# A change to a kernel

A Trainium2 kernel in Tile. Each change is traced through the code before it is run; then its result is given, and at the end why.

## The inputs

From the reference program:

~~~python
D_MODEL = 2048
BATCH = 1
SEQ = 512
DEPTH = 1
MIX_WIDTH = D_MODEL
MLA_WIDTH = D_MODEL // 2
HGRN_WIDTH = MIX_WIDTH - MLA_WIDTH
MLA_HEADS = 8
MLA_V_DIM = MLA_WIDTH // MLA_HEADS
MLA_NOPE_DIM = 128
MLA_ROPE_DIM = 64
MLA_Q_RANK = D_MODEL // 4
MLA_KV_RANK = D_MODEL // 8
ROPE_BASE = 10000.0
Q_BLOCK = 128
HGRN_HEADS = 8
HGRN_KEY_DIM = 128
HGRN_VAL_DIM = HGRN_WIDTH // HGRN_HEADS
HGRN_QK_WIDTH = HGRN_HEADS * HGRN_KEY_DIM
HGRN_CHUNK = 64
D_FF = 4 * D_MODEL
NORM_EPS = 1e-6
N_MOD = 6
IN_WIDTH = MLA_Q_RANK + MLA_KV_RANK + MLA_ROPE_DIM + 3 * HGRN_QK_WIDTH + 2 * HGRN_WIDTH
kernel_name = "hymba_mla_hgrn2_adaln_encoder_layer"
_drawn_inputs = setup_inputs
def setup_inputs(seed: int = 0) -> dict:
    key = jax.random.key(seed)
    ks = jax.random.split(key, 24)
    f32 = jnp.float32
    def nrm(k, shape, fan_in, s=1.0):
        return jax.random.normal(k, shape, f32) * (s * fan_in ** -0.5)
    def gain(k, shape):
        return 1.0 + 0.05 * jax.random.normal(k, shape, f32)
    offs = jax.random.randint(ks[2], (BATCH, 1), 0, 1024, dtype=jnp.int32)
    positions = (jnp.arange(SEQ, dtype=jnp.int32)[None, :] + offs).astype(jnp.int32)
    return {
        "x": jax.random.normal(ks[0], (BATCH, SEQ, D_MODEL), f32),
        "c": jax.random.normal(ks[1], (BATCH, D_MODEL), f32),
        "positions": positions,
        "w_mod": nrm(ks[3], (DEPTH, D_MODEL, N_MOD * D_MODEL), D_MODEL, 0.5),
        "b_mod": 0.01 * jax.random.normal(ks[4], (DEPTH, N_MOD * D_MODEL), f32),
        "pre_mix_g": gain(ks[5], (DEPTH, D_MODEL)),
        "post_mix_g": gain(ks[6], (DEPTH, D_MODEL)),
        "pre_mlp_g": gain(ks[7], (DEPTH, D_MODEL)),
        "post_mlp_g": gain(ks[8], (DEPTH, D_MODEL)),
        "w_in": nrm(ks[9], (DEPTH, D_MODEL, IN_WIDTH), D_MODEL),
        "q_norm_g": gain(ks[10], (DEPTH, MLA_Q_RANK)),
        "kv_norm_g": gain(ks[11], (DEPTH, MLA_KV_RANK)),
        "w_uq": nrm(ks[12], (DEPTH, MLA_Q_RANK, MLA_HEADS * (MLA_NOPE_DIM + MLA_ROPE_DIM)), MLA_Q_RANK),
        "w_ukv": nrm(ks[13], (DEPTH, MLA_KV_RANK, MLA_HEADS * (MLA_NOPE_DIM + MLA_V_DIM)), MLA_KV_RANK),
        "hgrn_norm_g": gain(ks[14], (DEPTH, HGRN_VAL_DIM)),
        "hgrn_lb_logits_fwd": 0.1 * jax.random.normal(ks[15], (DEPTH + 1, HGRN_QK_WIDTH), f32),
        "hgrn_lb_logits_bwd": 0.1 * jax.random.normal(ks[16], (DEPTH + 1, HGRN_QK_WIDTH), f32),
        "w_out": nrm(ks[17], (DEPTH, MIX_WIDTH, D_MODEL), MIX_WIDTH),
        "w_up": nrm(ks[18], (DEPTH, D_MODEL, D_FF), D_MODEL),
        "w_down": nrm(ks[19], (DEPTH, D_FF, D_MODEL), D_FF),
    }
def setup_inputs(seed=0):
    import zlib
    import numpy as np
    out = dict(_drawn_inputs(seed))
    spreads = {}
    factors = {'b_mod': 3.315,
     'post_mix_g': 3.703,
     'pre_mlp_g': 3.606,
     'post_mlp_g': 3.915,
     'q_norm_g': 8.0,
     'kv_norm_g': 8.0,
     'hgrn_norm_g': 17.537,
     'hgrn_lb_logits_fwd': 3.898,
     'hgrn_lb_logits_bwd': 4.306}
    for name, (base, spread) in spreads.items():
        noise = np.random.default_rng([zlib.crc32(name.encode()), seed]).standard_normal(out[name].shape)
        drawn = base * np.exp(spread * noise) if base else spread * noise
        out[name] = __import__('jax').numpy.asarray(drawn.astype(out[name].dtype))
    for name, factor in factors.items():
        out[name] = (out[name] * factor).astype(out[name].dtype)
    return out
~~~

## The kernel

This version passes the check below. Parts that the changes do not touch are left out, as marked.

~~~python
from contextlib import ExitStack
import numpy as np
import concourse.bass as bass
import concourse.tile as tile
from concourse import mybir
from concourse.masks import make_identity
from concourse._compat import with_exitstack
F32 = mybir.dt.float32
F32R = mybir.dt.float32r
I32 = mybir.dt.int32
U32 = mybir.dt.uint32
AF = mybir.ActivationFunctionType
ALU = mybir.AluOpType
AX = mybir.AxisListType
PSUM = bass.MemoryType.PSUM
DRAM = bass.MemoryType.DRAM
P = 128
S = 512
NT = S // P
D = 2048
KD = D // P
FF = 8192
HEADS = 8
EPS = 1e-6
O_Q, O_KV, O_HQ, O_FF, O_FB, O_HI, O_HG = 0, 512, 832, 1856, 2880, 3904, 4928
SM_SCALE = 192.0 ** -0.5
LEVELS = [1, 2, 4, 8, 16, 32, 64]
MAGIC = 12582912.0
PRI = 4000
def _pieces(value, n):
    out, rest = [], np.float64(value)
    for _ in range(n):
        p = np.array([rest], np.float32)
        p.view(np.uint32)[:] &= np.uint32(0xFFFFF000)
        out.append(float(p[0]))
        rest = rest - np.float64(p[0])
    return out
@with_exitstack
def encoder_layer(ctx: ExitStack, tc: tile.TileContext, a, out):
    nc = tc.nc
    def pool(name, bufs=1, **kw):
        return tc.tile_pool(name=name, bufs=bufs, reuse_waits="tile", **kw)
    def ap(t, off, dims):
        return bass.AP(t.tensor, t.offset + off, [list(t.ap[0])] + [list(d) for d in dims])
    const = ctx.enter_context(pool("const"))
    stream = ctx.enter_context(pool("stream", 3))
    small = ctx.enter_context(pool("small", 2))
    banks = {}
    def psum(n_mm, n_sd):
        if banks:
            banks["ctx"].close()
        banks["ctx"] = ExitStack()
        banks["mm"] = banks["ctx"].enter_context(pool("mm", n_mm, space=PSUM))
        banks["sd"] = banks["ctx"].enter_context(pool("sd", n_sd, space=PSUM))
# ... lines 55 to 58 left out
    w_mod, w_in, w_uq, w_ukv = a["w_mod"][0], a["w_in"][0], a["w_uq"][0], a["w_ukv"][0]
    w_out, w_up, w_down = a["w_out"][0], a["w_up"][0], a["w_down"][0]
    x2_d = dram.tile([S, D], F32, name="x2_d")
    def mmt(name):
        return banks["mm"].tile([P, 512], F32, tag="mm", name=name)
    def sdt(name):
        return banks["sd"].tile([P, 512], F32, tag="sd", name=name)
    ident = const.tile([P, P], F32, name="ident")
    make_identity(nc, ident)
    ones = const.tile([P, P], F32, name="ones")
    nc.vector.memset(ones, 1.0)
    eps = const.tile([P, 1], F32, name="eps")
    nc.vector.memset(eps, EPS)
    cols = const.tile([P, 112], F32, name="cols")
    cols2 = const.tile([P, 38], F32, name="cols2")
    cond = const.tile([P, KD], F32, name="cond")
    lbA = const.tile([P, 16], F32, name="lbA")
    lbN = const.tile([P, 16], F32, name="lbN")
    lbB = const.tile([P, 16], F32, name="lbB")
    hgb = const.tile([P, P], F32, name="hgb")
    cosT = const.tile([P, NT, 64], F32, name="cosT")
    sinT = const.tile([P, NT, 64], F32, name="sinT")
    hs = const.tile([P, KD], F32, name="hs")
    hb = const.tile([P, KD], F32, name="hb")
    hs2 = const.tile([P, KD], F32, name="hs2")
    hb2 = const.tile([P, KD], F32, name="hb2")
    def rows(v, lo, hi):
        return v[0, lo * P:hi * P].rearrange("(r p) -> r p", p=P)
    with pool("setup") as sp:
        st1 = sp.tile([112, P], F32, name="st1")
        st2 = sp.tile([38, P], F32, name="st2")
        with tc.high_priority(offset=20000):
# ... lines 91 to 100 left out
        ps = sdt("ps_st1")
        nc.tensor.transpose(ps[:, :112], st1, ident[:112, :112])
        nc.vector.tensor_copy(cols, ps[:, :112])
        ps = sdt("ps_st2")
        nc.tensor.transpose(ps[:, :38], st2, ident[:38, :38])
        nc.vector.tensor_copy(cols2, ps[:, :38])
        th = sp.tile([P, KD], F32, name="cth")
        nc.scalar.activation(th, cols[:, 0:16], AF.Tanh, scale=0.5)
        nc.vector.scalar_tensor_tensor(cond, th, 1.0, cols[:, 0:16], ALU.add, ALU.mult)
        nc.vector.tensor_scalar(cond, cond, 0.5, None, ALU.mult)
        lb = sp.tile([P, 16], F32, name="lb")
        mx = sp.tile([P, 16], F32, name="lmx")
        e0 = sp.tile([P, 16], F32, name="le0")
        e1 = sp.tile([P, 16], F32, name="le1")
        for d in range(2):
            l0 = cols2[:, 6 + 16 * d:14 + 16 * d]
            l1 = cols2[:, 14 + 16 * d:22 + 16 * d]
            o = slice(8 * d, 8 * d + 8)
            nc.vector.tensor_tensor(mx[:, o], l0, l1, ALU.max)
            nc.vector.tensor_tensor(e0[:, o], l0, mx[:, o], ALU.subtract)
            nc.vector.tensor_tensor(e1[:, o], l1, mx[:, o], ALU.subtract)
        nc.scalar.activation(e0, e0, AF.Exp)
        nc.scalar.activation(e1, e1, AF.Exp)
        nc.vector.tensor_tensor(e1, e1, e0, ALU.add)
        nc.vector.reciprocal(e1, e1)
        nc.vector.tensor_tensor(lb, e0, e1, ALU.mult)
        nc.vector.tensor_scalar(lbA, lb, -0.5, 0.5, ALU.mult, ALU.add)
        nc.vector.tensor_scalar(lbN, lb, 0.5, -0.5, ALU.mult, ALU.add)
        nc.vector.tensor_scalar(lbB, lb, 0.5, 0.5, ALU.mult, ALU.add)
        nc.vector.tensor_scalar(hgb, hgb, 0.5, None, ALU.mult)
    g_mix, g_mlp = cols[:, 16:32], cols[:, 32:48]
    b_sa, b_ca, b_sm, b_cm = cols[:, 48:64], cols[:, 64:80], cols[:, 80:96], cols[:, 96:112]
    gq, gkv = cols2[:, 0:4], cols2[:, 4:6]
    def rope_tables(sp):
        posi = sp.tile([P, NT], I32, name="posi")
        nc.scalar.dma_start(posi, a["positions"][0].rearrange("(t p) -> p t", p=P), allow_slow_non_contiguous=True)
        ifq = sp.tile([P, 32], F32, name="ifq")
        nc.scalar.dma_start(ifq, a["inv_freq"][0:1, :].partition_broadcast(P)[:, 0, :])
        posf = sp.tile([P, NT], F32, name="posf")
        nc.vector.tensor_copy(posf, posi)
        ang = sp.tile([P, NT, 32], F32, name="ang")
        nh = sp.tile([P, NT, 32], F32, name="nh")
        nl = sp.tile([P, NT, 32], F32, name="nl")
        for t in range(NT):
            nc.vector.tensor_scalar(ang[:, t, :], ifq, posf[:, t:t + 1], None, ALU.mult)
        inv2pi = float(np.float32(1.0 / (2.0 * np.pi)))
        nc.vector.tensor_scalar(nl, ang, inv2pi, MAGIC, ALU.mult, ALU.add)
        nc.vector.tensor_scalar(nl, nl, MAGIC, None, ALU.subtract)
        nc.vector.tensor_scalar(nh, nl, 1.0 / 2048.0, MAGIC, ALU.mult, ALU.add)
        nc.vector.tensor_scalar(nh, nh, MAGIC, 2048.0, ALU.subtract, ALU.mult)
        nc.vector.tensor_tensor(nl, nl, nh, ALU.subtract)
        for c in _pieces(2.0 * np.pi, 4):
            nc.vector.scalar_tensor_tensor(ang, nh, -c, ang, ALU.mult, ALU.add)
            nc.vector.scalar_tensor_tensor(ang, nl, -c, ang, ALU.mult, ALU.add)
        pi_lo = float(np.nextafter(np.float32(np.pi), np.float32(0)))
        nc.vector.tensor_scalar(ang, ang, pi_lo, -pi_lo, ALU.min, ALU.max)
        s1 = sp.tile([P, NT, 32], F32, name="s1")
        nc.scalar.activation(s1, ang, AF.Sin)
        sh = sp.tile([P, NT, 32], F32, name="shalf")
# ... lines 160 to 165 left out
    def load(pieces, nk, w, own=None):
        raw = own() if own else stream.tile([P, 1024], F32, tag="raw", name="raw", bufs=4)
        v = raw[:, :nk * w].rearrange("p (k n) -> p k n", k=nk)
        off = 0
        for src, n in pieces:
            nc.sync.dma_start(v[:, :, off:off + n], src)
            off += n
        return raw, v
    def split(raw, n):
        H = stream.tile([P, 1024], F32R, tag="wH", name="wH")
        nc.scalar.copy(H[:, :n], raw[:, :n])
        L = stream.tile([P, 1024], F32R, tag="wL", name="wL", bufs=2)
        nc.vector.tensor_tensor(L[:, :n], raw[:, :n], H[:, :n].bitcast(F32), ALU.subtract)
        return H, L
    def wslice(w, k0, nk, c0, n):
        return w[k0 * P:(k0 + nk) * P, c0:c0 + n].rearrange("(k p) n -> p k n", p=P)
    def chunk(pieces, nk, w):
        with tc.high_priority(offset=PRI):
            raw, _ = load(pieces, nk, w)
            H, L = split(raw, nk * w)
        return [t[:, :nk * w].rearrange("p (k n) -> p k n", k=nk) for t in (H, L)]
    def mm3(o, s_h, s_l, m_h, m_l, first, last):
        nc.tensor.matmul(o, s_h, m_h, start=first, stop=False)
        nc.tensor.matmul(o, s_h, m_l, start=False, stop=False)
        nc.tensor.matmul(o, s_l, m_h, start=False, stop=last)
    def hl(h_out, l_out, src):
        nc.scalar.copy(h_out, src)
        nc.vector.tensor_tensor(l_out, src, h_out.bitcast(F32), ALU.subtract)
    def rstd(r, ss, n):
        nc.scalar.activation(r, ss, AF.Sqrt, bias=eps[:, 0:1], scale=1.0 / n)
        nc.vector.reciprocal(r, r)
    def interleave(units, n):
        for _ in range(n):
            if units:
                units.pop(0)()
    def mod_block(col, fin, on_pe=False, w=512, own=None, pri=PRI):
        st = {}
        nk = 1024 // w
        def step(c):
            def run():
                with tc.high_priority(offset=pri):
                    _, v = load([(wslice(w_mod, nk * c, nk, col, w), w)], nk, w, own)
                    for k in range(nk):
                        kt = nk * c + k
                        if on_pe:
                            if kt == 0:
                                st["ps"] = sdt("modps")
                            nc.tensor.matmul(st["ps"][0:1, :w], cond[:, kt:kt + 1], v[:, k, :],
                                             start=(kt == 0), stop=(kt == KD - 1))
                        elif kt == 0:
                            st["acc"] = small.tile([P, 512], F32, tag="modacc", name="modacc")
                            nc.vector.tensor_scalar(st["acc"][:, :w], v[:, k, :], cond[:, 0:1], None, ALU.mult)
                        else:
                            nc.vector.scalar_tensor_tensor(st["acc"][:, :w], v[:, k, :], cond[:, kt:kt + 1],
                                                           st["acc"][:, :w], ALU.mult, ALU.add)
            return run
        def end():
            with tc.high_priority(offset=pri):
                if on_pe:
                    row = small.tile([P, 512], F32, tag="modacc", name="modrow")
                    nc.scalar.copy(row[0:1, :w], st["ps"][0:1, :w])
                    fin(row[0:1, :w], ones[0:1, :])
                else:
                    fin(st["acc"][:, :w], ones)
        return [step(c) for c in range(KD // nk)] + [end]
    def to_cols(dst, b):
        def fin(acc, one):
            ps = sdt("modc")
            n = dst.shape[-1]
            for j in range(n):
                nc.tensor.matmul(ps[:, j:j + 1], acc[:, j * P:(j + 1) * P], one[:, 0:1], start=True, stop=True)
            nc.vector.tensor_tensor(dst, ps[:, 0:n], b, ALU.add)
        return fin
    def to_scale(dst, b, g):
        def fin(acc, one):
            to_cols(dst, b)(acc, one)
            nc.vector.scalar_tensor_tensor(dst, dst, 1.0, g, ALU.add, ALU.mult)
        return fin
    def to_row(dst, col, gv, gcol):
        def fin(acc, one):
            bb = gp.tile([P, 512], F32, tag="modb", name="modb", bufs=1)
            nc.sync.dma_start(bb, a["b_mod"][0:1, col:col + 512].partition_broadcast(P)[:, 0, :])
            gb = gp.tile([P, 512], F32, tag="modg", name="modg", bufs=1)
            nc.sync.dma_start(gb, gv[0:1, gcol:gcol + 512].partition_broadcast(P)[:, 0, :])
            ps = sdt("modr")
            nc.tensor.matmul(ps, one, acc, start=True, stop=True)
            nc.vector.tensor_tensor(dst, ps, bb, ALU.add)
            nc.vector.tensor_tensor(dst, dst, gb, ALU.mult)
        return fin
    def blk(t, i):
        return t[:, 4 * i:4 * i + 4]
    with ExitStack() as ph:
        hp = ph.enter_context(pool("hp"))
        hH = hp.tile([P, KD, S], F32R, name="hH")
        hL = hp.tile([P, KD, S], F32R, name="hL")
        hg = ph.enter_context(pool("hg"))
        masks = hg.tile([P, len(LEVELS), P], U32, name="masks")
        nc.sync.dma_start(masks, a["masks"].rearrange("l s t -> s l t"))
        gt_t = {}
        def q_tile():
            return hg.tile([P, S], F32, tag="q", name="q", bufs=2)
        def z_tile():
            return hg.tile([P, 2, S], F32, tag="z", name="z", bufs=2)
        def v_tile():
            return hg.tile([P, NT, 256], F32, tag="v", name="v", bufs=2)
        def gate_finish(t, g):
            th = hg.tile([P, S], F32, tag="q", name="gth", bufs=2)
            nc.scalar.activation(th, g[:, t, :], AF.Tanh, scale=0.5)
            nc.vector.scalar_tensor_tensor(g[:, t, :], th, 1.0, g[:, t, :], ALU.add, ALU.mult)
            gv = g[:, t, :].rearrange("p (h e) -> p h e", h=4)
            nc.vector.tensor_tensor(gv, gv, hgb[:, None, :].broadcast_to([P, 4, P]), ALU.mult)
        def pair_pieces(kind, p, k0, nk):
            o1, o2 = (O_HQ, O_FF) if kind == "qf" else (O_FB, O_HI)
            return [(wslice(w_in, k0, nk, o1 + 256 * p, 256), 256), (wslice(w_in, k0, nk, o2 + 256 * p, 256), 256)]
        def group_pieces(gid, k0, nk):
            kind, p = gid
            if kind == "hg":
                return [(wslice(w_in, k0, nk, O_HG + 512 * p, 512), 512)], 512
            if kind == "ql":
                return [(wslice(w_in, k0, nk, O_Q, 512), 512)], 512
            if kind == "kv":
                return [(wslice(w_in, k0, nk, O_KV, 320), 320)], 320
            return pair_pieces(kind, p, k0, nk), 512
        def bank_mms(gid, n, o, kt, H, L, k, first, last):
            kind = gid[0]
            if kind in ("hg", "ql", "kv"):
                w = 320 if kind == "kv" else 512
                ts_ = slice(n * P, (n + 1) * P)
                mm3(o[:, :w], hH[:, kt, ts_], hL[:, kt, ts_], H[:, k, :], L[:, k, :], first, last)
            elif kind == "qf" or n < 2:
                ns = slice(n * P, (n + 1) * P)
                mm3(o, H[:, k, ns], L[:, k, ns], hH[:, kt, :], hL[:, kt, :], first, last)
            else:
                for t in (2 * n - 4, 2 * n - 3):
                    ts_ = slice(t * P, (t + 1) * P)
                    ov = o[:, (t % 2) * 256:(t % 2) * 256 + 256]
                    mm3(ov, hH[:, kt, ts_], hL[:, kt, ts_], H[:, k, 256:512], L[:, k, 256:512],
                        first and t % 2 == 0, last and t % 2 == 1)
        def group_mms(gid, pss, kt, H, L, k, first, last):
            for n in range(4):
                bank_mms(gid, n, pss[n], kt, H, L, k, first, last)
        def run_block(gid, k0, k1, units, per):
            pss = [mmt(f"g{gid[0]}{gid[1]}_{n}") for n in range(4)]
            for kt in range(k0, k1, 2):
                pcs, w = group_pieces(gid, kt, 2)
                H, L = chunk(pcs, 2, w)
                interleave(units, per)
                for n in range(4):
                    for k in range(2):
                        bank_mms(gid, n, pss[n], kt + k, H, L, k, kt + k == k0, kt + k == k1 - 1)
            return pss
        def start_block(gid, k0, k1, units, per, tiles):
            hl_ = []
            for kt in range(k0, k1, 2):
                pcs, w = group_pieces(gid, kt, 2)
                hl_.append(chunk(pcs, 2, w))
                interleave(units, per)
            for n, d in enumerate(acc_dst(gid, tiles)):
                ps = mmt(f"s{gid[0]}_{n}")
                for kt in range(k0, k1):
                    H, L = hl_[(kt - k0) // 2]
                    bank_mms(gid, n, ps, kt, H, L, kt % 2, kt == k0, kt == k1 - 1)
                with tc.high_priority(offset=PRI):
                    if k0 == 0:
                        nc.scalar.copy(d, ps)
                    else:
                        nc.vector.tensor_tensor(d, d, ps, ALU.add)
        def acc_dst(gid, tiles):
            kind = gid[0]
            if kind == "hg":
                return [tiles[gid][:, t, :] for t in range(NT)]
            if kind == "qf":
                q0, q1, z0, z1 = tiles[gid]
                return [q0, q1, z0[:, 0, :], z1[:, 0, :]]
            z0, z1, v = tiles[gid]
            return [z0[:, 1, :], z1[:, 1, :], v[:, 0:2, :].rearrange("p a b -> p (a b)"),
                    v[:, 2:4, :].rearrange("p a b -> p (a b)")]
        def evac_direct(gid, pss, tiles):
            d = acc_dst(gid, tiles)
            ctx_ = tc.high_priority(offset=PRI)
            ctx_.__enter__()
            for n in range(4):
                if gid[0] == "qf" and n >= 2 or gid[0] == "bi" and n < 2:
                    nc.scalar.activation(d[n], pss[n], AF.Tanh, scale=0.5)
                else:
                    nc.scalar.copy(d[n], pss[n])
            ctx_.__exit__(None, None, None)
        def hgrn_head(hd, q, z, v, j, gate):
            w = wk
            KR = w.tile([P, 2, S], F32, tag="KR", name="KR")
            QP = w.tile([P, 2, S], F32, tag="QP", name="QP")
            A = w.tile([P, NT, S], F32, tag="A", name="A")
# ... lines 358 to 362 left out
            M = w.tile([P, S], F32, tag="M", name="M", bufs=2)
# ... lines 364 to 371 left out
            for h in LEVELS + [128, 256]:
                if h < 128:
                    M = w.tile([P, S], F32, tag="M", name="M", bufs=2)
# ... lines 375 to 415 left out
                if h < 128:
                    odd = LEVELS.index(h) % 2
                    T2 = w.tile([P, 3, np_], F32, tag=f"T{2 + odd}", name="T2")
# ... lines 419 to 425 left out
                    T = T2
# ... lines 427 to 432 left out
            r_t = w.tile([P, S], F32, tag="M", name="rt", bufs=2).rearrange("p (t e) -> p t e", t=NT)
            ss = small.tile([P, NT], F32, tag="ss", name="ss")
# ... lines 435 to 443 left out
            hl(recH[:, :, hd, :], recL[:, :, hd, :], ps.rearrange("p (t s) -> p t s", t=NT))
        def hgrn_pair(p, tiles, raw):
            q0, q1, z0, z1 = tiles[("qf", p)]
            v = tiles[("bi", p)][2]
            for j, (q, z) in enumerate(((q0, z0), (q1, z1))):
                if raw:
                    nc.scalar.activation(z, z, AF.Tanh, scale=0.5)
                hgrn_head(2 * p + j, q, z, v, j, gt_t[p // 2])
        def pair_tiles(kind, p, tiles):
            if kind == "qf":
                tiles[("qf", p)] = [q_tile(), q_tile(), z_tile(), z_tile()]
            else:
                tiles[("bi", p)] = tiles[("qf", p)][2:] + [v_tile()]
        tiles = {}
        with pool("start", side="right") as stp:
            xn = stp.tile([P, NT, D], F32, name="xn")
            ss = small.tile([P, NT], F32, tag="ssl", name="ssx")
            with tc.high_priority(offset=15000):
                for t in range(NT):
                    nc.sync.dma_start(xn[:, t, :], x_d[t * P:(t + 1) * P, :])
            def mraw():
                return stp.tile([P, 1024], F32, tag="mraw", name="mraw", bufs=5)
            bounds = [0, 2, 4, 8, 12, 16]
            mod = []
            for i in range(5):
                k0, k1 = bounds[i], bounds[i + 1]
                w = (k1 - k0) * P
                mod.append(mod_block(P * k0, to_cols(hb[:, k0:k1], b_sa[:, k0:k1]), False, w, mraw)
                           + mod_block(2048 + P * k0, to_scale(hs[:, k0:k1], b_ca[:, k0:k1], g_mix[:, k0:k1]),
                                       False, w, mraw))
            for u in mod[0]:
                u()
            for t in range(NT):
# ... lines 477 to 481 left out
            g0 = hg.tile([P, NT, 512], F32, tag="gate", name="gate", bufs=2)
            gt_t[0] = g0
            tiles[("hg", 0)] = g0
            pair_tiles("qf", 0, tiles)
            pair_tiles("bi", 0, tiles)
            g1 = hg.tile([P, NT, 512], F32, tag="gate", name="gate", bufs=2)
            gt_t[1] = g1
            order = [("hg", 0), ("qf", 0), ("bi", 0)]
            res = [banks["mm"].tile([P, 512], F32, tag="res", name=f"res{t}", bufs=4) for t in range(NT)]
            for i in range(5):
                k0, k1 = bounds[i], bounds[i + 1]
                for kt in range(k0, k1):
                    ps = sdt("xT")
                    for t in range(NT):
                        nc.tensor.transpose(ps[:, t * P:(t + 1) * P], xn[:, t, kt * P:(kt + 1) * P], ident)
                    hv = stp.tile([P, S], F32, tag="hv", name="hv", bufs=2)
                    nc.scalar.activation(hv, ps, AF.Identity, scale=hs[:, kt:kt + 1], bias=hb[:, kt:kt + 1])
                    hl(hH[:, kt, :], hL[:, kt, :], hv)
                nxt = mod[i + 1] if i < 4 else []
                for gid in order:
                    start_block(gid, k0, k1, nxt, 3, tiles)
                for kt in range(k0, k1, 2):
                    pcs, w = group_pieces(("hg", 1), kt, 2)
                    H, L = chunk(pcs, 2, w)
                    interleave(nxt, 2)
                    for k in range(2):
                        group_mms(("hg", 1), res, kt + k, H, L, k, kt + k == 0, kt + k == KD - 1)
                interleave(nxt, len(nxt))
            for t in range(NT):
                nc.scalar.copy(g1[:, t, :], res[t])
            for t in range(NT):
                gate_finish(t, g0)
                gate_finish(t, g1)
        psum(5, 3)
        with pool("trig", side="right") as tp:
            rope_tables(tp)
        recp = ctx.enter_context(pool("recp", side="right"))
        recH = recp.tile([P, NT, 8, P], F32R, name="recH")
        recL = recp.tile([P, NT, 8, P], F32R, name="recL")
        wk_ctx = ExitStack()
        wk = wk_ctx.enter_context(pool("wk", side="right"))
        units = []
        for i in range(4):
            units += mod_block(3 * 2048 + 512 * i, to_cols(blk(hb2, i), blk(b_sm, i)))
            units += mod_block(4 * 2048 + 512 * i, to_scale(blk(hs2, i), blk(b_cm, i), blk(g_mlp, i)))
        hgrn_pair(0, tiles, True)
        for p in range(1, 4):
            for kind in ("qf", "bi"):
                gid = (kind, p)
                pss = run_block(gid, 0, KD, units, 1)
                pair_tiles(kind, p, tiles)
                evac_direct(gid, pss, tiles)
            hgrn_pair(p, tiles, False)
        wk_ctx.close()
        fr_ctx = ExitStack()
        front = fr_ctx.enter_context(pool("front", side="right"))
        kvH = front.tile([P, 2, S], F32R, name="kvH")
        kvL = front.tile([P, 2, S], F32R, name="kvL")
        qlH = front.tile([P, 4, S], F32R, name="qlH")
        qlL = front.tile([P, 4, S], F32R, name="qlL")
        krr = small.tile([P, NT, 64], F32, tag="krr", name="krr", bufs=1)
        for gid, w, dH, dL, gain in ((("kv", 0), 256, kvH, kvL, gkv), (("ql", 0), 512, qlH, qlL, gq)):
            pss = run_block(gid, 0, KD, units, 1)
            if w == 256:
                t4 = v_tile()
                dst = [t4[:, t, :] for t in range(NT)]
            else:
                t2 = [z_tile(), z_tile()]
                dst = [t2[t // 2][:, t % 2, :] for t in range(NT)]
            ss = small.tile([P, NT], F32, tag="ssl", name="ssl")
            hi = tc.high_priority(offset=PRI)
            hi.__enter__()
            for t in range(NT):
                nc.scalar.activation(dst[t], pss[t][:, :w], AF.Square, accum_out=ss[:, t:t + 1])
                if w == 256:
                    nc.vector.tensor_copy(krr[:, t, :], pss[t][:, 256:320])
            rstd(ss, ss, w)
            for t in range(NT):
                nc.vector.tensor_scalar(dst[t], pss[t][:, :w], ss[:, t:t + 1], None, ALU.mult)
            hi.__exit__(None, None, None)
            for kt in range(w // P):
                ps = sdt("latT")
                for t in range(NT):
                    nc.tensor.transpose(ps[:, t * P:(t + 1) * P], dst[t][:, kt * P:(kt + 1) * P], ident)
                nc.scalar.activation(dH[:, kt, :], ps, AF.Copy, scale=gain[:, kt:kt + 1])
                nc.vector.scalar_tensor_tensor(dL[:, kt, :], ps, gain[:, kt:kt + 1], dH[:, kt, :].bitcast(F32),
                                               ALU.mult, ALU.subtract)
    attp = ctx.enter_context(pool("attp"))
    atH = attp.tile([P, NT, 8, P], F32R, name="atH")
    atL = attp.tile([P, NT, 8, P], F32R, name="atL")
    with ExitStack() as ph:
        rop = ph.enter_context(pool("rop"))
        QS = rop.tile([P, HEADS, S], F32R, name="QS")
        KS = rop.tile([P, S], F32R, name="KS")
        KX = rop.tile([P, S], F32R, name="KX")
        def rotate(dst, src, t, n, tmp):
            c = cosT[:, t, :][:, None, :].broadcast_to([P, n, 64])
            nc.vector.tensor_tensor(dst, src, c, ALU.mult)
            for o in (0, 32):
                s_ = sinT[:, t, o:o + 32][:, None, :].broadcast_to([P, n, 32])
                nc.vector.tensor_tensor(tmp[:, :, o:o + 32], src[:, :, 32 - o:64 - o], s_, ALU.mult)
            nc.vector.tensor_tensor(dst, dst, tmp, ALU.add)
        with pool("rtmp", 2) as rt:
            ps = sdt("krT")
            for t in range(NT):
                rk = rt.tile([P, 2, 64], F32, tag="rk", name="rk")
                tmp = rt.tile([P, 1, 64], F32, tag="rkt", name="rkt")
                rotate(rk[:, 0:1, :], krr[:, t:t + 1, :], t, 1, tmp)
                nc.vector.tensor_copy(rk[:, 1, :], rk[:, 0, :])
                nc.tensor.transpose(ps[:, t * P:(t + 1) * P], rk.rearrange("p a b -> p (a b)"), ident)
            hl(KS, KX, ps)
            pss = [mmt(f"qr{t}") for t in range(NT)]
            for k0 in range(0, 4, 2):
                src = w_uq[k0 * P:(k0 + 2) * P, :].rearrange("(k p) (h c) -> p k h c", p=P, c=192)
                with tc.high_priority(offset=PRI):
                    raw = stream.tile([P, 1024], F32, tag="raw", name="raw", bufs=4)
# ... lines 598 to 600 left out
                    H, L = split(raw, 1024)
# ... lines 602 to 607 left out
            for t in range(NT):
                rq = rt.tile([P, HEADS, 2, 64], F32, tag="rq", name="rq")
                tmp = rt.tile([P, HEADS, 64], F32, tag="rqt", name="rqt")
# ... lines 611 to 623 left out
        def weights(pp):
            with tc.high_priority(offset=PRI):
                raw = stream.tile([P, 1024], F32, tag="raw", name="raw", bufs=4)
                rv = raw.rearrange("p (k h c) -> p k h c", k=4, h=2)
                src = w_uq.rearrange("(k p) (h c) -> p k h c", p=P, c=192)
                for j in range(2):
                    nc.sync.dma_start(rv[:, :, j, :], src[:, :, 2 * pp + j, 0:P])
                qw = [t.rearrange("p (k h c) -> p k h c", k=4, h=2) for t in split(raw, 1024)]
            kw = [t.rearrange("p k (h b c) -> p k h b c", h=2, b=2)
                  for t in chunk([(wslice(w_ukv, 0, 2, 512 * pp, 512), 512)], 2, 512)]
            wts[pp] = qw + kw
        def project(hd):
# ... lines 636 to 642 left out
            qH = hd_p.tile([P, S], F32R, tag="qH", name="qH")
            qL = hd_p.tile([P, S], F32R, tag="qL", name="qL")
# ... lines 645 to 648 left out
            kH = hd_p.tile([P, S], F32R, tag="kH", name="kH")
            kL = hd_p.tile([P, S], F32R, tag="kL", name="kL")
            hl(kH, kL, ps)
            qk[hd] = (qH, qL, kH, kL)
            if j == 0:
                vH = hd_p.tile([P, NT, 256], F32R, tag="vH", name="vH")
                vL = hd_p.tile([P, NT, 256], F32R, tag="vL", name="vL")
# ... lines 656 to 666 left out
        def scores(hd, t):
# ... lines 668 to 673 left out
            st = small.tile([P, 4], F32, tag="sm", name="sm", bufs=4)
            nc.vector.reduce_max(st[:, 0:1], ps, axis=AX.X)
            nc.vector.tensor_scalar(st[:, 1:2], st[:, 0:1], -SM_SCALE, None, ALU.mult)
            pe = hd_p.tile([P, S], F32, tag="pe", name="pe")
# ... lines 678 to 681 left out
        def flip(hd, t):
            if t == 0:
                pt_t[hd] = (hd_p.tile([P, NT, S], F32R, tag="pH", name="pH", bufs=1),
                            hd_p.tile([P, NT, S], F32R, tag="pL", name="pL", bufs=1))
            pH, pL = pt_t[hd]
            pe = pe_t.pop((hd, t))
            pt = mmt("pT")
            for k in range(NT):
                nc.tensor.transpose(pt[:, k * P:(k + 1) * P], pe[:, k * P:(k + 1) * P], ident)
            ts_ = slice(t * P, (t + 1) * P)
            hl(pH[:, :, ts_], pL[:, :, ts_], pt.rearrange("p (k s) -> p k s", k=NT))
        def weigh(hd):
            pp, j = hd // 2, hd % 2
            vH, vL = vv[pp]
            pH, pL = pt_t.pop(hd)
            ps = mmt("av")
            for k in range(NT):
                mm3(ps, vH[:, k, j * P:(j + 1) * P], vL[:, k, j * P:(j + 1) * P], pH[:, k, :], pL[:, k, :],
                    k == 0, k == NT - 1)
            hl(atH[:, :, hd, :], atL[:, :, hd, :], ps.rearrange("p (t s) -> p t s", t=NT))
# ... lines 702 to 722 left out
    def cat(kt):
        return (atH, atL, kt) if kt < 8 else (recH, recL, kt - 8)
    gp = ctx.enter_context(pool("gp"))
    G = gp.tile([P, D], F32, name="G")
    with ExitStack() as ph:
        wo = ph.enter_context(pool("wo"))
        GA = wo.tile([P, D], F32, name="GA")
        mix = wo.tile([P, NT, D], F32, name="mix")
        ssm = small.tile([P, NT, 4], F32, tag="ssm", name="ssm", bufs=1)
        late, units = units, []
        for i in range(4):
            units += mod_block(2 * 2048 + 512 * i, to_row(GA[:, 512 * i:512 * i + 512], 2 * 2048 + 512 * i,
                                                         a["post_mix_g"], 512 * i))
        units += late
        kts = list(range(8, 16)) + list(range(8))
        def project_out(c, toks, per):
            pss = {t: mmt(f"wo{t}") for t in toks}
            for i in range(0, KD, 2):
                H, L = chunk([(wslice(w_out, kts[i], 2, 512 * c, 512), 512)], 2, 512)
                interleave(units, per)
                for t in toks:
                    for k in range(2):
                        cH, cL, kk = cat(kts[i] + k)
                        mm3(pss[t], cH[:, t, kk, :], cL[:, t, kk, :], H[:, k, :], L[:, k, :],
                            i + k == 0, i + k == KD - 1)
            cs = slice(512 * c, 512 * c + 512)
            for t in toks:
                jk = wo.tile([P, S], F32, tag="jk", name="jk", bufs=1)
                nc.scalar.activation(jk, pss[t], AF.Square, accum_out=ssm[:, t, c:c + 1])
                nc.vector.tensor_tensor(mix[:, t, cs], pss[t], GA[:, cs], ALU.mult)
        def residual(t):
            xr = wo.tile([P, D], F32, tag="xr", name="xr", bufs=2)
            nc.sync.dma_start(xr, x_d[t * P:(t + 1) * P, :])
            m = mix[:, t, :]
            r = small.tile([P, 2], F32, tag="r2", name="r2")
            nc.vector.reduce_sum(r[:, 0:1], ssm[:, t, :], axis=AX.X)
            rstd(r[:, 0:1], r[:, 0:1], D)
            nc.vector.scalar_tensor_tensor(m, m, r[:, 0:1], xr, ALU.mult, ALU.add)
            nc.sync.dma_start(x2_d[t * P:(t + 1) * P, :], m)
            nc.scalar.activation(xr, m, AF.Square, accum_out=r[:, 1:2])
            rstd(r[:, 1:2], r[:, 1:2], D)
            nc.vector.tensor_scalar(xr, m, r[:, 1:2], None, ALU.mult)
            for g in range(4):
                ps = sdt("x2T")
                for k in range(4):
                    nc.tensor.transpose(ps[:, k * P:(k + 1) * P], xr[:, (4 * g + k) * P:(4 * g + k + 1) * P], ident)
                hv = wo.tile([P, S], F32, tag="hv2", name="hv2", bufs=2)
                for k in range(4):
                    kt = 4 * g + k
                    ks = slice(k * P, (k + 1) * P)
                    if k % 2:
                        nc.scalar.activation(hv[:, ks], ps[:, ks], AF.Identity, scale=hs2[:, kt:kt + 1],
                                             bias=hb2[:, kt:kt + 1])
                    else:
                        nc.vector.tensor_scalar(hv[:, ks], ps[:, ks], hs2[:, kt:kt + 1], hb2[:, kt:kt + 1],
                                                ALU.mult, ALU.add)
                cH, cL, kk = cat(4 * g)
                hl(cH[:, t, kk:kk + 4, :], cL[:, t, kk:kk + 4, :], hv.rearrange("p (k s) -> p k s", k=4))
        for c in range(3):
            project_out(c, range(NT), 2)
        for t0 in (0, 2):
            project_out(3, (t0, t0 + 1), 2)
            for t in (t0, t0 + 1):
                residual(t)
    with ExitStack() as ph:
        ml = ph.enter_context(pool("ml"))
        y = ml.tile([P, NT, D], F32, name="y")
        units = []
        for i in range(4):
            units += mod_block(5 * 2048 + 512 * i, to_row(G[:, 512 * i:512 * i + 512], 5 * 2048 + 512 * i,
                                                         a["post_mlp_g"], 512 * i))
        NG = FF // 512
        def up(g, halves=((0, 4),)):
            pss = [mmt(f"up{n}") for n in range(4)]
            for t0, t1 in halves:
                for k0 in range(0, KD, 2):
                    H, L = chunk([(wslice(w_up, k0, 2, 512 * g, 512), 512)], 2, 512)
                    interleave(units, 1 if g > 1 else 0)
                    for n in range(4):
                        ns = slice(n * P, (n + 1) * P)
                        o = pss[n][:, t0 * P:t1 * P]
                        for k in range(2):
                            cH, cL, kk = cat(k0 + k)
                            mm3(o, H[:, k, ns], L[:, k, ns], cH[:, t0:t1, kk, :], cL[:, t0:t1, kk, :],
                                k0 + k == 0, k0 + k == KD - 1)
            uH = ml.tile([P, 4, S], F32R, tag="uH", name="uH", bufs=2)
            uL = ml.tile([P, 4, S], F32R, tag="uL", name="uL", bufs=2)
            for n in range(4):
                r = ml.tile([P, S], F32, tag="relu", name="relu", bufs=2)
                nc.scalar.activation(r, pss[n], AF.Relu)
                nc.vector.tensor_tensor(r, r, r, ALU.mult)
                hl(uH[:, n, :], uL[:, n, :], r)
            return uH, uL
        def down(g, u):
            uH, uL = u
            for c in range(4):
                pss = [mmt(f"dn{t}") for t in range(NT)]
                for k0 in range(0, 4, 2):
                    H, L = chunk([(wslice(w_down, 4 * g + k0, 2, 512 * c, 512), 512)], 2, 512)
# ... lines 822 to 832 left out
        def down_last(g, u):
            uH, uL = u
            held = []
            for i in range(8):
                c, k0 = i // 2, 2 * (i % 2)
                with tc.high_priority(offset=PRI):
# ... lines 839 to 841 left out
                    H = ap(dH, o, [[1, 1024]])
                    L = ap(dL, o, [[1, 1024]])
                    hl(H, L, raw)
                held.append((ap(dH, o, [[512, 2], [1, 512]]), ap(dL, o, [[512, 2], [1, 512]])))
            for t in range(NT):
                ts_ = slice(t * P, (t + 1) * P)
                xr = ml.tile([P, D], F32, tag="x2r", name="x2r")
                nc.sync.dma_start(xr, x2_d[t * P:(t + 1) * P, :])
                r = small.tile([P, 6], F32, tag="r6", name="r6")
                for c in range(4):
                    cs = slice(512 * c, 512 * c + 512)
                    ps = mmt(f"dl{t}")
                    for k in range(4):
                        H, L = held[2 * c + k // 2]
# ... lines 856 to 858 left out
                    jk = ml.tile([P, S], F32, tag="relu", name="yjk", bufs=2)
# ... lines 860 to 873 left out
_INS = ["x", "c", "positions", "w_mod", "b_mod", "pre_mix_g", "post_mix_g", "pre_mlp_g", "post_mlp_g", "w_in",
        "q_norm_g", "kv_norm_g", "w_uq", "w_ukv", "hgrn_norm_g", "hgrn_lb_logits_fwd", "hgrn_lb_logits_bwd",
        "w_out", "w_up", "w_down"]
def _constants():
    s = np.arange(P)[:, None]
    t = np.arange(P)[None, :]
    masks = np.stack([((s // h) ^ 1) == (t // h) for h in LEVELS]).astype(np.uint32)
    inv_freq = (10000.0 ** (-np.arange(32) / 32.0)).astype(np.float32)
    return {"masks": masks, "inv_freq": inv_freq[None, :]}
def build(nc, shapes):
    aps = {n: nc.dram_tensor(f"in_{n}_dram", s, mybir.dt.from_np(np.dtype(d)), kind="ExternalInput").ap()
           for n, (s, d) in shapes.items()}
    out = nc.dram_tensor("out_0_dram", (1, S, D), F32, kind="ExternalOutput").ap()
    with tile.TileContext(nc) as tc:
        encoder_layer(tc, aps, out[0])
def kernel(**inputs):
    import concourse.bacc as bacc
    from concourse.bass_utils import run_bass_kernel_spmd
    arrays = {n: np.ascontiguousarray(inputs[n]) for n in _INS}
    arrays.update(_constants())
    nc = bacc.Bacc("TRN2", target_bir_lowering=False, num_devices=1)
    build(nc, {n: (v.shape, v.dtype) for n, v in arrays.items()})
    r = run_bass_kernel_spmd(nc, [{f"in_{n}_dram": v for n, v in arrays.items()}], core_ids=[0])
    return r.results[0]["out_0_dram"]
~~~

## The check

Each version is built for the chip and then run in the instruction-level simulator with its race detector on. The run must end, and the outputs must be finite and agree with the reference within bounds. A version can fail by a data race, a semaphore race, a deadlock, NaN or inf, wrong values, a read of memory that it has not written, or a refusal by the build. The simulator fills memory that was never written with NaN and refuses most reads of bytes that still belong to an earlier tile. Tile gives a tile its slot at its first write; tiles of one tag take their slots in the order in which the code first writes them, while other ready work may be reordered; a deadlock over slots is found when the kernel is built.

## Change 1, to the kernel above

~~~diff
--- before.py
+++ after.py
@@ -127,7 +127,6 @@
         nc.vector.tensor_scalar(lbA, lb, -0.5, 0.5, ALU.mult, ALU.add)
         nc.vector.tensor_scalar(lbN, lb, 0.5, -0.5, ALU.mult, ALU.add)
         nc.vector.tensor_scalar(lbB, lb, 0.5, 0.5, ALU.mult, ALU.add)
-        nc.vector.tensor_scalar(hgb, hgb, 0.5, None, ALU.mult)
     g_mix, g_mlp = cols[:, 16:32], cols[:, 32:48]
     b_sa, b_ca, b_sm, b_cm = cols[:, 48:64], cols[:, 64:80], cols[:, 80:96], cols[:, 96:112]
     gq, gkv = cols2[:, 0:4], cols2[:, 4:6]
@@ -198,59 +197,49 @@
         for _ in range(n):
             if units:
                 units.pop(0)()
-    def mod_block(col, fin, on_pe=False, w=512, own=None, pri=PRI):
+    def mod_block(spans, fin, own=None):
         st = {}
+        w = sum(n for _, n in spans)
         nk = 1024 // w
         def step(c):
             def run():
-                with tc.high_priority(offset=pri):
-                    _, v = load([(wslice(w_mod, nk * c, nk, col, w), w)], nk, w, own)
+                with tc.high_priority(offset=PRI):
+                    _, v = load([(wslice(w_mod, nk * c, nk, col, n), n) for col, n in spans], nk, w, own)
                     for k in range(nk):
                         kt = nk * c + k
-                        if on_pe:
-                            if kt == 0:
-                                st["ps"] = sdt("modps")
-                            nc.tensor.matmul(st["ps"][0:1, :w], cond[:, kt:kt + 1], v[:, k, :],
-                                             start=(kt == 0), stop=(kt == KD - 1))
-                        elif kt == 0:
-                            st["acc"] = small.tile([P, 512], F32, tag="modacc", name="modacc")
+                        if kt == 0:
+                            st["acc"] = small.tile([P, 1024], F32, tag="modacc", name="modacc", bufs=1)
                             nc.vector.tensor_scalar(st["acc"][:, :w], v[:, k, :], cond[:, 0:1], None, ALU.mult)
                         else:
                             nc.vector.scalar_tensor_tensor(st["acc"][:, :w], v[:, k, :], cond[:, kt:kt + 1],
                                                            st["acc"][:, :w], ALU.mult, ALU.add)
             return run
         def end():
-            with tc.high_priority(offset=pri):
-                if on_pe:
-                    row = small.tile([P, 512], F32, tag="modacc", name="modrow")
-                    nc.scalar.copy(row[0:1, :w], st["ps"][0:1, :w])
-                    fin(row[0:1, :w], ones[0:1, :])
-                else:
-                    fin(st["acc"][:, :w], ones)
+            with tc.high_priority(offset=PRI):
+                fin(st["acc"])
         return [step(c) for c in range(KD // nk)] + [end]
-    def to_cols(dst, b):
-        def fin(acc, one):
+    def to_cols(h_b, h_s, b_b, b_s, g):
+        def fin(acc):
             ps = sdt("modc")
-            n = dst.shape[-1]
-            for j in range(n):
-                nc.tensor.matmul(ps[:, j:j + 1], acc[:, j * P:(j + 1) * P], one[:, 0:1], start=True, stop=True)
-            nc.vector.tensor_tensor(dst, ps[:, 0:n], b, ALU.add)
-        return fin
-    def to_scale(dst, b, g):
-        def fin(acc, one):
-            to_cols(dst, b)(acc, one)
-            nc.vector.scalar_tensor_tensor(dst, dst, 1.0, g, ALU.add, ALU.mult)
+            n = h_b.shape[-1]
+            for j in range(2 * n):
+                nc.tensor.matmul(ps[:, j:j + 1], acc[:, j * P:(j + 1) * P], ones[:, 0:1], start=True, stop=True)
+            nc.vector.tensor_tensor(h_b, ps[:, 0:n], b_b, ALU.add)
+            nc.vector.tensor_tensor(h_s, ps[:, n:2 * n], b_s, ALU.add)
+            nc.vector.scalar_tensor_tensor(h_s, h_s, 1.0, g, ALU.add, ALU.mult)
         return fin
     def to_row(dst, col, gv, gcol):
-        def fin(acc, one):
-            bb = gp.tile([P, 512], F32, tag="modb", name="modb", bufs=1)
-            nc.sync.dma_start(bb, a["b_mod"][0:1, col:col + 512].partition_broadcast(P)[:, 0, :])
-            gb = gp.tile([P, 512], F32, tag="modg", name="modg", bufs=1)
-            nc.sync.dma_start(gb, gv[0:1, gcol:gcol + 512].partition_broadcast(P)[:, 0, :])
-            ps = sdt("modr")
-            nc.tensor.matmul(ps, one, acc, start=True, stop=True)
-            nc.vector.tensor_tensor(dst, ps, bb, ALU.add)
-            nc.vector.tensor_tensor(dst, dst, gb, ALU.mult)
+        def fin(acc):
+            for o in (0, 512):
+                bb = gp.tile([P, 512], F32, tag="modb", name="modb", bufs=1)
+                nc.sync.dma_start(bb, a["b_mod"][0:1, col + o:col + o + 512].partition_broadcast(P)[:, 0, :])
+                gb = gp.tile([P, 512], F32, tag="modg", name="modg", bufs=1)
+                nc.sync.dma_start(gb, gv[0:1, gcol + o:gcol + o + 512].partition_broadcast(P)[:, 0, :])
+                ps = sdt("modr")
+                nc.tensor.matmul(ps, ones, acc[:, o:o + 512], start=True, stop=True)
+                d = dst[:, o:o + 512]
+                nc.vector.tensor_tensor(d, ps, bb, ALU.add)
+                nc.vector.tensor_tensor(d, d, gb, ALU.mult)
         return fin
     def blk(t, i):
         return t[:, 4 * i:4 * i + 4]
@@ -271,9 +260,10 @@
         def gate_finish(t, g):
             th = hg.tile([P, S], F32, tag="q", name="gth", bufs=2)
             nc.scalar.activation(th, g[:, t, :], AF.Tanh, scale=0.5)
-            nc.vector.scalar_tensor_tensor(g[:, t, :], th, 1.0, g[:, t, :], ALU.add, ALU.mult)
+            nc.gpsimd.tensor_scalar(th, th, 0.5, 0.5, ALU.mult, ALU.add)
+            nc.gpsimd.tensor_tensor(g[:, t, :], g[:, t, :], th, ALU.mult)
             gv = g[:, t, :].rearrange("p (h e) -> p h e", h=4)
-            nc.vector.tensor_tensor(gv, gv, hgb[:, None, :].broadcast_to([P, 4, P]), ALU.mult)
+            nc.gpsimd.tensor_tensor(gv, gv, hgb[:, None, :].broadcast_to([P, 4, P]), ALU.mult)
         def pair_pieces(kind, p, k0, nk):
             o1, o2 = (O_HQ, O_FF) if kind == "qf" else (O_FB, O_HI)
             return [(wslice(w_in, k0, nk, o1 + 256 * p, 256), 256), (wslice(w_in, k0, nk, o2 + 256 * p, 256), 256)]
@@ -468,9 +458,9 @@
             for i in range(5):
                 k0, k1 = bounds[i], bounds[i + 1]
                 w = (k1 - k0) * P
-                mod.append(mod_block(P * k0, to_cols(hb[:, k0:k1], b_sa[:, k0:k1]), False, w, mraw)
-                           + mod_block(2048 + P * k0, to_scale(hs[:, k0:k1], b_ca[:, k0:k1], g_mix[:, k0:k1]),
-                                       False, w, mraw))
+                ks = slice(k0, k1)
+                mod.append(mod_block([(P * k0, w), (2048 + P * k0, w)],
+                                     to_cols(hb[:, ks], hs[:, ks], b_sa[:, ks], b_ca[:, ks], g_mix[:, ks]), mraw))
             for u in mod[0]:
                 u()
             for t in range(NT):
@@ -499,7 +489,7 @@
                     hl(hH[:, kt, :], hL[:, kt, :], hv)
                 nxt = mod[i + 1] if i < 4 else []
                 for gid in order:
-                    start_block(gid, k0, k1, nxt, 3, tiles)
+                    start_block(gid, k0, k1, nxt, 2, tiles)
                 for kt in range(k0, k1, 2):
                     pcs, w = group_pieces(("hg", 1), kt, 2)
                     H, L = chunk(pcs, 2, w)
@@ -522,8 +512,8 @@
         wk = wk_ctx.enter_context(pool("wk", side="right"))
         units = []
         for i in range(4):
-            units += mod_block(3 * 2048 + 512 * i, to_cols(blk(hb2, i), blk(b_sm, i)))
-            units += mod_block(4 * 2048 + 512 * i, to_scale(blk(hs2, i), blk(b_cm, i), blk(g_mlp, i)))
+            units += mod_block([(3 * 2048 + 512 * i, 512), (4 * 2048 + 512 * i, 512)],
+                               to_cols(blk(hb2, i), blk(hs2, i), blk(b_sm, i), blk(b_cm, i), blk(g_mlp, i)))
         hgrn_pair(0, tiles, True)
         for p in range(1, 4):
             for kind in ("qf", "bi"):
@@ -730,9 +720,9 @@
         mix = wo.tile([P, NT, D], F32, name="mix")
         ssm = small.tile([P, NT, 4], F32, tag="ssm", name="ssm", bufs=1)
         late, units = units, []
-        for i in range(4):
-            units += mod_block(2 * 2048 + 512 * i, to_row(GA[:, 512 * i:512 * i + 512], 2 * 2048 + 512 * i,
-                                                         a["post_mix_g"], 512 * i))
+        for i in range(2):
+            c = 2 * 2048 + 1024 * i
+            units += mod_block([(c, 1024)], to_row(GA[:, 1024 * i:1024 * i + 1024], c, a["post_mix_g"], 1024 * i))
         units += late
         kts = list(range(8, 16)) + list(range(8))
         def project_out(c, toks, per):
@@ -788,9 +778,9 @@
         ml = ph.enter_context(pool("ml"))
         y = ml.tile([P, NT, D], F32, name="y")
         units = []
-        for i in range(4):
-            units += mod_block(5 * 2048 + 512 * i, to_row(G[:, 512 * i:512 * i + 512], 5 * 2048 + 512 * i,
-                                                         a["post_mlp_g"], 512 * i))
+        for i in range(2):
+            c = 5 * 2048 + 1024 * i
+            units += mod_block([(c, 1024)], to_row(G[:, 1024 * i:1024 * i + 1024], c, a["post_mlp_g"], 1024 * i))
         NG = FF // 512
         def up(g, halves=((0, 4),)):
             pss = [mmt(f"up{n}") for n in range(4)]
~~~

### Trace

1. Hunks in order.
- Setup: the halving of `hgb` goes.
- `mod_block`: takes `spans`; `w` is their sum; the `on_pe` path goes; tag `modacc` changes from [P,512] with 2 slots to [P,1024] with `bufs=1`.
- `to_cols`/`to_scale`: merged into one closure over one `sd` bank, 2n columns.
- `to_row`: loops over two halves; tags `modb`, `modg`, `sd`.
- `gate_finish`: three elementwise operations move to gpsimd.
- `start` phase: one block per `i` with two spans, pool tag `mraw`; `start_block` interleaves 2 instead of 3.
- Later units: hb2/hs2 are merged into four blocks; GA and G become two blocks each, 1024 wide.

2. Gate arithmetic. Before: (tanh+1)·g·(0.5·hgb). After: `th` becomes 0.5·th+0.5, then g·th, then ·hgb. The results are equal. Is each operand legal for gpsimd? `th`, `g` and `hgb` are all SBUF; the Trainium skill (GPSIMD Engine Reference) bars only PSUM there. Its warning about stale reads concerns partitions written by a different core. These operations stay on their own partitions, and Tile supplies the semaphores. Closed.

3. Shapes in `mod_block`. First trip, i=0: w = 256+256 = 512, nk = 2, 8 steps plus `end`, 9 units. i=2: w = 1024, nk = 1, 16 steps plus `end`, 17 units. `load` writes `v[:, :, off:off + n]` at offsets 0 and w/2, so all nk·w = 1024 columns are written. acc holds shift columns first, then scale columns.

4. `to_cols`: n=2 reads acc columns 0..511 as j=0..3; n=4 reads 0..1023 as j=0..7. `ps[:, 0:n]` is shift and `ps[:, n:2 * n]` is scale, matching the span order. Each one-column matmul has `start=True` and is complete, so clearing the bank's bits loses no sum. hb and hs for block i are complete before their readers: `interleave(nxt, len(nxt))` drains each list, and mod[0] runs at once. Closed.

5. `to_row`: `ones` [P,P] against 512 columns fills one bank, legal. `modb` is rewritten in the second half after its reader in the first half, which stands earlier. `modacc` space is 2·2048 = 4096 bytes before and 1·4096 after, no growth. Closed.

6. Does one `modacc` slot suffice? It does if every block reaches `end` before the next block's kt==0 write. In the `start` phase the lists are drained in order. For the hb2/hs2 units: w=1024, 17 units each, 4·17 = 68. Printed consumers: `run_block(gid, 0, KD, units, 1)` makes 8 trips, for p=1..3 and two kinds: 48. The kv and ql groups add 16. Total 64. Three blocks take 51; the fourth has run 13 steps (kt 0..12). Left are kt 13, 14, 15 and `end`. Lines 702 to 722, where attention runs, are left out and so are parts of other functions; no printed line there pops units. `late, units = units, []` exists precisely to carry a remainder.

7. Next, `units` gets the two GA blocks first, and only then `units += late`. GA block 0, step 0 executes `st["acc"] = small.tile(... tag="modacc" ... bufs=1)` and writes it. The slot still belongs to the fourth hb2/hs2 acc, whose accessors include kt 13..15 and the matmuls of `end`, which come after all 34 GA units. Before the change: 8 blocks of 9 units = 72, 64 consumed, so one block was also open (one step done), but two slots let the GA blocks pass. Now one is left.

8. Could the late steps be run ahead, since ready work may be reordered? Late step kt=13 needs a `raw` tile from `stream`, tag `raw`, `bufs=4`. Tiles of that tag are first written in code order. GA step 0's raw stands earlier; its only reader is the `tensor_scalar` that needs the `modacc` slot. GA step 1's reader accumulates into the same acc. These raws, with the weight chunks between them, fill four slots and the GA ones never free. So late kt=13 cannot load, `end` cannot run, and the slot is not released. The cycle is modacc → late raw → GA raw → modacc. High priority does not break it, because it is over slots.

9. Does GA reach its readers in code? `project_out(0, range(NT), 2)` makes 8 trips and pops 16 units: exactly the 16 steps of GA block 0. Its `end`, unit 17, is first popped at c=1. Yet c=0 ends with `nc.vector.tensor_tensor(mix[:, t, cs], pss[t], GA[:, cs], ALU.mult)`. GA[:, 0:512] is written nowhere before that read. Before, a block had 9 units, so columns 0..511 were ready. This is a second fault, a read of columns not yet written, and it does not depend on omitted lines.

10. G blocks: 34 units, popped one per trip from g=2 at 8 per call, so they finish by g=6. The readers of G lie in partly omitted `down_last`; nothing printed there contradicts the order.

11. Weighing. Two faults: the slot cycle over `modacc`, and the read of GA before its write. The GA read needs the sums of `project_out` c=0, whose weight chunks queue for the same jammed `raw` slots, so the schedule stalls before it. The build looks for slot cycles before any simulated read. The remaining doubt is an omitted line that pops the four leftover units, which would leave the unwritten read as the failure, or a builder that objects to that read first. The forecast is a deadlock found at build.

Verdict before the run: it deadlocks (chance of passing: 2 in 100).

### Result

The version deadlocked.

~~~text
DeadlockException: Deadlock detected!
Tile modacc_7288 (needed by I-7289, InstTensorScalarPtr from kernel.py::212) is waiting for a slot of tag 'modacc' (without tag= or offset=, a tile's tag is its name) of pool 'small' (bufs=1); all of that tag's slots are held by modacc_5369.
Tile raw_7353 (needed by I-7354, InstDMACopy from kernel.py::170) is waiting for a slot of tag 'raw' (without tag= or offset=, a tile's tag is its name) of pool 'stream' (bufs=4); all of that tag's slots are held by raw_7286, raw_7290, raw_7323, raw_7326.
Tile modb_7599 (needed by I-7600, InstDMACopy from kernel.py::235) is waiting for a slot of tag 'modb' (without tag= or offset=, a tile's tag is its name) of pool 'gp' (bufs=1); all of that tag's slots are held by modb_7591.
Tile modg_7601 (needed by I-7602, InstDMACopy from kernel.py::237) is waiting for a slot of tag 'modg' (without tag= or offset=, a tile's tag is its name) of pool 'gp' (bufs=1); all of that tag's slots are held by modg_7593.
Tile xr_8622 (needed by I-8623, InstDMACopy from kernel.py::745) is waiting for a slot of tag 'xr' (without tag= or offset=, a tile's tag is its name) of pool 'wo' (bufs=2); all of that tag's slots are held by xr_8350, xr_8410.
If the tiles on a line above must be live at the same time, raise bufs= for their tag or give some of them another tag.
  line 885, in kernel: build(nc, {n: (v.shape, v.dtype) for n, v in arrays.items()})
  line 877, in build: with tile.TileContext(nc) as tc:
~~~

## Trying a fix

Steps 6 to 8 found this cycle: modacc_5369 is the fourth hb2/hs2 sum, modacc_7288 the first GA sum, and raw_7353 waits behind raw_7286, raw_7290, raw_7323 and raw_7326. Step 9's early GA read is mended too. The modb, modg and xr lines are likely consequences.

~~~diff
--- before.py
+++ after.py
@@ -720,9 +720,7 @@
         mix = wo.tile([P, NT, D], F32, name="mix")
         ssm = small.tile([P, NT, 4], F32, tag="ssm", name="ssm", bufs=1)
-        late, units = units, []
         for i in range(2):
             c = 2 * 2048 + 1024 * i
             units += mod_block([(c, 1024)], to_row(GA[:, 1024 * i:1024 * i + 1024], c, a["post_mix_g"], 1024 * i))
-        units += late
         kts = list(range(8, 16)) + list(range(8))
         def project_out(c, toks, per):
@@ -770,5 +768,5 @@
                 hl(cH[:, t, kk:kk + 4, :], cL[:, t, kk:kk + 4, :], hv.rearrange("p (k s) -> p k s", k=4))
         for c in range(3):
-            project_out(c, range(NT), 2)
+            project_out(c, range(NT), 3)
         for t0 in (0, 2):
             project_out(3, (t0, t0 + 1), 2)
~~~

The leftover units, at most 4, now precede the GA blocks, so one modacc slot is always released before its next owner. Popping 3 per trip gives 24 by the first read of GA, which needs 4 + 17 = 21, and 48 by c=1, above the total of 38. No tile grows. The remaining risk is a fault in left-out lines or in the moved gate operations, hidden so far by the build error; it looks small. Chance of passing: 90 in 100.

The patched version passed the check.

The run confirms that the slot cycle is gone and that, with the early GA read mended as well, the check finds no further fault; it was not run on a chip. The patch cures the fault for the check. It gives up placing the leftover units after the GA ones. That exactly 4 are left supposes that no left-out line adds to `units` or pops from it. More pops in the kv or ql `run_block` could close the old sum too. Neither hunk was tested alone.

## Why change 1 failed

Two rules decide the case: tiles of one tag are first written in the order in which the code writes them, as the check states, and a slot is freed only after the tile's last use. With `bufs=1`, the first write of the next sum therefore waits until the open sum has reached its `end`. Here the rest of the open sum could not run ahead of that write, because its `raw` loads stand in code order behind the GA loads, whose readers wait for the `modacc` slot. Before the change a second `modacc` slot let the GA sums pass the open one.

The second fault, counted but not run alone, has its own rule: a tile's columns must be written in code order before their first reader. Blocks of 9 units had met it with 16 pops, and a block of 17 does not.

On a chip. The build stops while the instructions are being ordered, so no program exists and nothing reaches a chip.

The trace in hindsight. The forecast of a deadlock at build was right. Steps 6 to 8 decided it: 68 − 64 = 4 units, then one slot.

Step 8 is false in detail: "These raws, with the weight chunks between them, fill four slots". By the ids the four held are likely all GA loads, and a weight chunk is the waiter.

Step 1 is false in "three elementwise operations move to gpsimd": two vector operations become three on gpsimd.

The deadlock settles the doubt of steps 6 and 11 about left-out lines that pop the whole remainder. Step 9's second fault is real by count but was never reached. The patched version lacks it, since `project_out(c, range(NT), 3)` pops 24 units in c=0. Step 11's view that the build stops before any simulated read agrees with the message.

To carry over. When accumulators are widened and their tag cut to one slot, count units against pops at each phase border, and check whether a deferred remainder is queued behind work that needs the same slot. Check also that each wider block's `end` is popped before its first reader.
